# A change to a kernel

A Trainium2 kernel in raw Bass. Each change is traced through the code before it is run; then its result is given, and at the end why.

## The inputs

From the reference program:

~~~python
D_MODEL = 1024
BATCH = 1
SEQ = 1024
DEPTH = 1
ATTN_HEADS = 4
HEAD_DIM = 64
V_DIM = 2 * HEAD_DIM
ATTN_WIDTH = ATTN_HEADS * V_DIM
QK_WIDTH = ATTN_HEADS * 2 * HEAD_DIM
POOL_WINDOWS = (2, 4, 8, 16)
POOL_GROUPS = len(POOL_WINDOWS)
POOL_GROUP_DIM = 128
POOL_WIDTH = POOL_GROUPS * POOL_GROUP_DIM
N_BRANCHES = 2
GATE_WIDTH = N_BRANCHES * D_MODEL
IN_COLS = 2 * QK_WIDTH + ATTN_WIDTH + POOL_WIDTH + GATE_WIDTH
D_FF = 4 * D_MODEL
BLOCK_Q = 128
EPS = 1e-6
NEG_BIG = -1e30
kernel_name = "hybrid_diffattn_pool_gated_block"
_drawn_inputs = setup_inputs
def setup_inputs(seed: int = 0) -> dict:
    key = jax.random.key(seed)
    ks = jax.random.split(key, 20)
    f = jnp.float32
    nrm = lambda k, shape, s: jax.random.normal(k, shape, f) * s
    return {
        "x": jax.random.normal(ks[0], (BATCH, SEQ, D_MODEL), f),
        "norm1_g": 1.0 + nrm(ks[1], (DEPTH, D_MODEL), 0.1),
        "w_in": nrm(ks[2], (DEPTH, D_MODEL, IN_COLS), D_MODEL ** -0.5),
        "b_gate": nrm(ks[3], (DEPTH, GATE_WIDTH), 0.1),
        "q_norm_g": 1.0 + nrm(ks[4], (DEPTH, HEAD_DIM), 0.1),
        "k_norm_g": 1.0 + nrm(ks[5], (DEPTH, HEAD_DIM), 0.1),
        "lam_params": nrm(ks[6], (DEPTH, 4, HEAD_DIM), 0.1),
        "subln_g": 1.0 + nrm(ks[7], (DEPTH, V_DIM), 0.1),
        "pool_w": nrm(ks[8], (DEPTH, POOL_GROUPS, POOL_GROUP_DIM, POOL_GROUP_DIM), POOL_GROUP_DIM ** -0.5),
        "pool_scale": 1.0 + nrm(ks[9], (DEPTH, POOL_WIDTH), 0.1),
        "w_up_attn": nrm(ks[10], (DEPTH, ATTN_WIDTH, D_MODEL), ATTN_WIDTH ** -0.5),
        "w_up_pool": nrm(ks[11], (DEPTH, POOL_WIDTH, D_MODEL), POOL_WIDTH ** -0.5),
        "w_o": nrm(ks[12], (DEPTH, D_MODEL, D_MODEL), D_MODEL ** -0.5),
        "norm2_g": 1.0 + nrm(ks[13], (DEPTH, D_MODEL), 0.1),
        "w_mlp_in": nrm(ks[14], (DEPTH, D_MODEL, D_FF), D_MODEL ** -0.5),
        "w_mlp_out": nrm(ks[15], (DEPTH, D_FF, D_MODEL), D_FF ** -0.5),
    }
def setup_inputs(seed=0):
    import zlib
    import numpy as np
    out = dict(_drawn_inputs(seed))
    spreads = {}
    factors = {}
    for name, (base, spread) in spreads.items():
        noise = np.random.default_rng([zlib.crc32(name.encode()), seed]).standard_normal(out[name].shape)
        drawn = base * np.exp(spread * noise) if base else spread * noise
        out[name] = __import__('jax').numpy.asarray(drawn.astype(out[name].dtype))
    for name, factor in factors.items():
        out[name] = (out[name] * factor).astype(out[name].dtype)
    return out
~~~

## The kernel

This version passes the check below. Parts that the changes do not touch are left out, as marked.

~~~python
from contextlib import ExitStack
import concourse.bass as bass
from concourse import mybir
F32 = mybir.dt.float32
F32R = mybir.dt.float32r
ALU = mybir.AluOpType
ACT = mybir.ActivationFunctionType
AX = mybir.AxisListType
P = 128
KB = 1024
def trunk_layer(nc, x, norm1_g, w_in, b_gate, q_norm_g, k_norm_g, lam_params, subln_g,
                pool_w, pool_scale, w_up_attn, w_up_pool, w_o, norm2_g, w_mlp_in, w_mlp_out, y):
# ... lines 13 to 15 left out
    HEADS = w_up_attn.shape[1] // VDIM
# ... lines 17 to 22 left out
    T = SEQ // P
# ... lines 24 to 42 left out
    with ExitStack() as ctx:
# ... lines 44 to 241 left out
        ROWS = HEADS * T
        STEPS = ROWS // 2
        W_LAG, O_LAG, SUM_LAG, N_LAG = 2, 3, 4, 5
        ALL_ROWS = ROWS + N_LAG
        def tile_of(u):
            return u // 2 % T
        def head_of(u):
            return 2 * (u // (2 * T)) + u % 2
        def rows_at(g, lag):
            return 0 <= g - lag < ROWS
        def turns_at(g):
            return g < ROWS and g % 2 == 1 and g // 2 + 1 < STEPS
# ... lines 254 to 257 left out
        for g in range(ALL_ROWS):
            if turns_at(g):
                uses_bank(("qk", g // 2 + 1), 2)
            if rows_at(g, W_LAG):
                uses_bank(("w", g - W_LAG, 0), 1)
            if rows_at(g, W_LAG) and tile_of(g - W_LAG) >= 4:
                uses_bank(("w", g - W_LAG, 1), 1)
        def score_view(u, c):
            n = (tile_of(u) + 1) * P
            if tile_of(u) < 4:
                return bank[:, 2 * (u % 2) + c, 0:n]
            return bank[:, 2 * c:2 * c + 2, :].rearrange("p a b -> p (a b)")[:, 0:n]
        def last_w(u):
            return TB_USE["w", u, int(tile_of(u) >= 4)]
# ... lines 272 to 408 left out
        def _(sp):
# ... lines 410 to 428 left out
            def store_attn(u):
                h, t = head_of(u), tile_of(u)
                sp.wait_ge(out_free, u + N_LAG - O_LAG + 1)
# ... lines 432 to 461 left out
            for g in range(ROWS // 2 + N_LAG):
# ... lines 463 to 708 left out
        def _(pool):
# ... lines 710 to 752 left out
            for g in range(ALL_ROWS):
                if rows_at(g, SUM_LAG):
                    output_scale((g - SUM_LAG) % 4, g - SUM_LAG)
                if g < ROWS and g % 2 == 0 and 2 <= g // 2 + 1 < STEPS:
# ... lines 757 to 773 left out
        def _(act):
            def split_hi(number, r, loads, slot, used=None, used_n=0, width=BLOCK):
                act.wait_ge(raw_in[r], 16 * loads)
                if used is not None:
                    wait(act, used, used_n)
                nc.scalar.activation(slot[0][:, 0:width], raw[r][:, 0:width], ACT.Copy).then_inc(w_hi, 1)
            def x_square(t):
                act.wait_ge(x_in[t % 4], 16 * (t // 4 + 1))
                wait(act, x_squared, t)
                nc.scalar.activation(square1[:], x_tile[t % 4][:], ACT.Square,
                                     accum_out=x_ss[:, t:t + 1]).then_inc(x_squared, 1)
            def x_hi(t, bs=(0, 1)):
                for b in bs:
                    act.wait_ge(xT_full, 2 * t + b + 1)
                    nc.scalar.activation(featT[0][:, 4 * b:4 * b + 4, t * P:(t + 1) * P],
                                         k4(bank[:, x_bank(t, b), :], 4), ACT.Copy).then_inc(xT_hi, 1)
            def qk_take(n):
                act.wait_ge(qk_full, n + 1)
                wait(act, qk_summed, n)
                nc.scalar.activation(qk_square[n > 1][:].rearrange("p a b -> p (a b)"), bank[:, qk_bank(n), :],
                                     ACT.Square).then_inc(qk_squared, 1)
                if n > 1:
                    act.wait_ge(tb_full, TB_USE["qk", n - 2])
                nc.scalar.activation(qk_row[n % 2][:], bank[:, qk_bank(n), :], ACT.Copy).then_inc(qk_taken, 1)
            def qk_hi(n):
                act.wait_ge(tb_full, TB_USE["qk", n])
                if n == 0:
                    act.wait_ge(col_ready, 3)
                rows = slice(n % T * P, (n % T + 1) * P)
                nc.scalar.activation(qT[n % 2][0][:], k4(bank[:, TB, 0:2 * P], 2), ACT.Copy).then_inc(tb_hi, 1)
                nc.scalar.activation(kT[0][:, :, rows], k4(bank[:, TB, 2 * P:4 * P], 2), ACT.Copy,
                                     scale=k_scale).then_inc(tb_hi, 1)
            def take_pool(b):
                act.wait_ge(pooled_full, b + 1)
                nc.scalar.activation(xpT[:, GROUPS - 1 - b // 2, HALVES[b % 2]], bank[:, POOLED, :],
                                     ACT.Copy).then_inc(pooled_taken, 1)
            def exponential(c, u):
                n = (tile_of(u) + 1) * P
                act.wait_ge(max_ready, 2 * u + c + 1)
                wait(act, w_tok_ready, u)
                nc.scalar.activation(prob[c][:, 0:n], score_view(u, c),
                                     ACT.Exp, bias=neg_max[u % 2][:, c:c + 1],
                                     accum_out=exp_sum[u % 2][:, c:c + 1]).then_inc(exp_ready, 1)
            def weights_hi(u, c):
                n = min(tile_of(u) + 1, 4) if c == 0 else tile_of(u) - 3
                act.wait_ge(tb_full, TB_USE["w", u, c])
                wait(act, out_full, u)
                nc.scalar.activation(wT[c][0][:, 0:n, :], k4(bank[:, TB, 0:n * P], n), ACT.Copy).then_inc(tb_hi, 1)
            def output_norm(u):
                act.wait_ge(a_scaled, u + 1)
                nc.scalar.activation(attn_norm[u % 2][:], o_sum[u % 2][:], ACT.Copy,
                                     scale=a_scale[u % 2]).then_inc(a_normed, 1)
            def output_part(v):
                act.wait_ge(out_full, v + 1)
                wait(act, out_free, v)
                if v < ROWS:
                    last = nc.scalar.activation(o_part[:], bank[:, OUT, P:2 * P], ACT.Copy)
                u = v + O_LAG - N_LAG
                if u >= 0:
                    h, t = head_of(u), tile_of(u)
                    if h < 2:
                        wait(act, attn_out[u % 2], 16 * (u // 2))
                        dst = attn_kept[u % 2][:, 0, :]
                    else:
                        dst = attnT[h][0][:, t * P:(t + 1) * P]
                    last = nc.scalar.activation(dst, bank[:, OUT, 2 * P:3 * P], ACT.Copy, scale=sub_scale)
                last.then_inc(out_part, 1)
            def output_square(u):
                act.wait_ge(out_free, u + 1)
                wait(act, a_mean, u)
                wait(act, a_squared, u)
                nc.scalar.activation(o_square[:], o_sum[u % 2][:], ACT.Square, scale=recip[u % 8][:, 0:1],
                                     accum_out=a_ss).then_inc(a_squared, 1)
            def qk_weights_hi(h2, piece):
                r = piece if h2 == 0 else piece % 2
                loads = 3 if h2 == 0 else 6 + 2 * (piece // 2)
                used = () if h2 == 0 else (qk_full, T)
                split_hi(qk_w(h2, piece), r, loads, slots[piece], *used)
            def pool_weights_hi(g):
                if g == 0:
                    act.wait_ge(w_ready, qk_w(0, 3))
# ... lines 855 to 862 stand in the diff
                    if not odd and 2 <= s + 1 < STEPS:
                        qk_take(s + 1)
                    if turns_at(g):
                        qk_hi(s + 1)
                if g in POOL_W_ROWS:
                    pool_weights_hi(POOL_W_ROWS.index(g) + 1)
                if g in (12, 13):
                    qk_weights_hi(1, 2 * g - 24)
                    qk_weights_hi(1, 2 * g - 23)
                if g in FIRST_W_ROWS:
                    for p in range(4):
                        if FIRST_W_ROWS[p] == g:
                            split_hi(FIRST_W + p, p, RAW_LOADS[p], slots[p], qk_full, STEPS)
                if g in LATE_ROWS:
                    for p in range(4, GP):
                        if LATE_ROWS[p - 4] == g:
                            late_weights(p)
                if rows_at(g, W_LAG):
                    weights_hi(g - W_LAG, 0)
                if g < ROWS:
                    exponential(0, g)
                if rows_at(g, O_LAG) or rows_at(g, N_LAG):
# ... lines 885 to 890 stand in the diff
                    output_square(g - O_LAG)
                if g in POOL_ROWS:
                    take_pool(POOL_ROWS.index(g))
                if g == ROWS:
                    keep_first(2)
                    c11_sigmoid(0)
                if g == ROWS + 1:
                    c11_sigmoid(1)
                if g == ROWS + 2:
                    keep_first(4)
                    side_round(1)
                    c11_sigmoid(2)
                if g == ROWS + 3:
                    c11_sigmoid(3)
                    side_round(2)
                if g == ROWS + 4:
                    keep_first(6)
                    c11_sigmoid(4)
                    keep_first(7)
                    gate_w_round(0, G5)
            def v_w_hi(i):
                act.wait_ge(raw_in[i], 16)
                nc.scalar.activation(v_w[0][:, 2 * i:2 * i + 2, :], k4(raw[i][:], 2), ACT.Copy).then_inc(w_hi, 1)
            def v_hi_part(t):
                act.wait_ge(v_full, t + 1)
                nc.scalar.activation(v_tok[:, :, t, 0, :], k4(bank[:, v_bank(t), :], HEADS), ACT.Copy).then_inc(v_hi, 1)
            act.dma_start(g_one[:], norm1_g).then_inc(g_in, 16)
            act.wait_ge(x0_in, 16)
            nc.scalar.activation(square1[:, LOW], x_tile[0][:, LOW], ACT.Square, scale=float(D) ** -0.5, accum_out=x_ss_half)
            act.wait_ge(x_in[0], 16)
            nc.scalar.activation(square1[:, HIGH], x_tile[0][:, HIGH], ACT.Square, scale=float(D) ** -0.5,
                                 accum_out=x_ss[:, 0:1]).then_inc(x_squared, 1)
            def g1_copy(i):
                act.wait_ge(vec_full, i + 1)
                nc.scalar.activation(g1_row[:, HALVES[i]], bank[:, (TB, OUT)[i], :], ACT.Copy).then_inc(g1_ready, 1)
            v_w_hi(0)
            x_hi(0, (0,))
            v_w_hi(1)
            x_hi(0, (1,))
            g1_copy(0)
            x_square(1)
            g1_copy(1)
            v_w_hi(2)
            v_w_hi(3)
            x_hi(1)
            x_square(2)
            for t in range(T):
                if 0 < t < T - 1:
                    x_hi(t + 1)
                if t + 3 < T:
                    x_square(t + 3)
                v_hi_part(t)
                if t in (2, 3):
                    qk_weights_hi(0, 2 * t - 4)
                    qk_weights_hi(0, 2 * t - 3)
                if t == 4:
                    act.wait_ge(lam_step, 2)
                    nc.scalar.activation(lam_exp, lam_sum, ACT.Exp).then_inc(lam_exped, 1)
                if t in (5, 6):
                    qk_take(t - 5)
                if t == 6:
                    pool_weights_hi(0)
            qk_hi(0)
            def keep_first(p):
                act.wait_ge(first_done, first_number(p, 0))
                if p == 0:
                    act.wait_ge(tb_full, TB_USE["qk", STEPS - 2])
                elif p == GP - 1:
                    act.wait_ge(out_free, ROWS + 2)
                else:
                    act.wait_ge(tile_out[0], 16 * p)
                nc.scalar.activation(out_tile[out_pair(p)][:], bank[:, first_bank(p), :], ACT.Copy).then_inc(first_kept, 1)
            def c11_sigmoid(p):
                act.wait_ge(first_done, first_number(p, 1))
                if p == GP - 1:
                    act.wait_ge(out_full, ROWS + 2)
                elif p > 0:
                    act.wait_ge(tile_out[1], 16 * p)
                nc.scalar.activation(out_tile[out_pair(p) + 1][:], bank[:, first_bank(p), :], ACT.Sigmoid,
                                     bias=col[:, BG + 2 * p:BG + 2 * p + 1]).then_inc(c11_gate, 1)
# ... lines 971 to 1178 left out
        def _(dve):
# ... lines 1180 to 1192 left out
                    dve.wait_ge(xT_hi, 2 * t + b + 1)
                    dst = (slice(None), slice(4 * b, 4 * b + 4), slice(t * P, (t + 1) * P))
                    nc.vector.tensor_tensor(featT[1][dst], k4(bank[:, x_bank(t, b), :], 4), featT[0][dst],
                                            ALU.subtract).then_inc(xT_split, 1)
            def vectors():
                dve.wait_ge(vec_in, 16 * 8)
                pairs = lam_in[:].rearrange("p (a b) c -> p a b c", b=2)
                nc.vector.tensor_tensor(lam_prod[:], pairs[:, :, 0, :], pairs[:, :, 1, :], ALU.mult).then_inc(lam_step, 1)
                dve.wait_ge(lam_step, 1)
                nc.vector.tensor_reduce(lam_sum, lam_prod[:], AX.X, ALU.add).then_inc(lam_step, 1)
                dve.wait_ge(lam_exped, 1)
                nc.vector.tensor_tensor(lam_diff, lam_exp[:, 1:2], lam_exp[:, 0:1], ALU.subtract).then_inc(lam_step, 1)
                dve.wait_ge(lam_step, 3)
                nc.vector.tensor_scalar(neg_lam, lam_diff, -LAMBDA_INIT, None, ALU.add).then_inc(lam_step, 1)
                dve.wait_ge(lam_step, 4)
                dve.wait_ge(vec_full, 3)
                nc.vector.tensor_copy(col[:], bank[:, OUT, 0:N_ROWS]).then_inc(col_ready, 1)
                dve.wait_ge(col_ready, 1)
                nc.vector.scalar_tensor_tensor(k_scale, col[:, QG:QG + 1], float(HEAD) ** -0.5, col[:, KG:KG + 1],
                                               ALU.mult, ALU.mult).then_inc(col_ready, 1)
                nc.vector.tensor_scalar(sub_scale, col[:, SG:SG + 1], 1.0 - LAMBDA_INIT, None,
                                        ALU.mult).then_inc(col_ready, 1)
                dve.wait_ge(col_ready, 3)
            def qk_sum(n):
                dve.wait_ge(qk_squared, n + 1)
                nc.vector.tensor_reduce(qk_ss[n % 2], qk_square[n > 1][:], AX.X, ALU.add).then_inc(qk_summed, 1)
            def qk_norm(n):
                dve.wait_ge(qk_inv, n + 1)
                dve.wait_ge(qk_taken, n + 1)
                rows = qk_row[n % 2][:].rearrange("p (g c) -> p g c", c=HEAD)
                nc.vector.tensor_tensor(rows, rows, qk_rstd[n % 2].unsqueeze(2).to_broadcast([P, 8, HEAD]),
                                        ALU.mult).then_inc(qk_normed, 1)
            def qk_lo(n):
                rows = slice(n % T * P, (n % T + 1) * P)
                dve.wait_ge(tb_hi, TB_HI["qk", n])
                nc.vector.tensor_tensor(qT[n % 2][1][:], k4(bank[:, TB, 0:2 * P], 2), qT[n % 2][0][:], ALU.subtract)
                nc.vector.scalar_tensor_tensor(kT[1][:, :, rows], k4(bank[:, TB, 2 * P:4 * P], 2), k_scale,
                                               kT[0][:, :, rows], ALU.mult, ALU.subtract).then_inc(tb_free, 1)
            def weights_lo(u, c):
                n = min(tile_of(u) + 1, 4) if c == 0 else tile_of(u) - 3
                dve.wait_ge(tb_hi, TB_HI["w", u, c])
                nc.vector.tensor_tensor(wT[c][1][:, 0:n, :], k4(bank[:, TB, 0:n * P], n), wT[c][0][:, 0:n, :],
                                        ALU.subtract).then_inc(tb_free, 1)
            def mask_diagonal(u):
                t = tile_of(u)
                dve.wait_ge(score_full, 2 * u + 2)
                if u == 0:
                    dve.wait_ge(const_ready, 2)
                cols = slice(t % 4 * P, (t % 4 + 1) * P)
                diagonal = bank[:, 1:4:2, cols] if t >= 4 else bank[:, 2 * (u % 2):2 * (u % 2) + 2, cols]
                nc.vector.tensor_tensor(diagonal, diagonal, mask[:].unsqueeze(1).to_broadcast([P, 2, P]),
                                        ALU.add).then_inc(masked, 1)
            def row_max(c, u):
                dve.wait_ge(masked, u + 1)
                nc.vector.tensor_reduce(neg_max[u % 2][:, c:c + 1],
                                        score_view(u, c), AX.X, ALU.max, negate=True).then_inc(max_ready, 1)
            def coefficients(u):
                dve.wait_ge(exp_ready, 2 * u + 2)
                nc.vector.reciprocal(recip[u % 8], exp_sum[u % 2]).then_inc(coef_step, 1)
                dve.wait_ge(coef_step, 2 * u + 1)
                nc.vector.scalar_tensor_tensor(coef, exp_sum[u % 2][:, 0:1], neg_lam, recip[u % 8][:, 1:2],
                                               ALU.mult, ALU.mult).then_inc(coef_step, 1)
            def weights(u):
                n = (tile_of(u) + 1) * P
                dve.wait_ge(coef_step, 2 * u + 2)
                if u > 1:
                    dve.wait_ge(tb_full, last_w(u - 2))
                nc.vector.scalar_tensor_tensor(w_tok[u % 2][:, 0:n], prob[1][:, 0:n], coef, prob[0][:, 0:n],
                                               ALU.mult, ALU.add).then_inc(w_tok_ready, 1)
            def output_sum(v):
                dve.wait_ge(out_part, v + 1)
                if v < ROWS:
                    last = nc.vector.tensor_tensor(o_sum[v % 2][:], bank[:, OUT, 0:P], o_part[:], ALU.add)
                u = v + O_LAG - N_LAG
                if u >= 0:
                    h, t = head_of(u), tile_of(u)
                    cols = slice(t * P, (t + 1) * P)
                    hi, lo = ((attn_kept[u % 2][:, 0, :], attn_kept[u % 2][:, 1, :]) if h < 2 else
                              (attnT[h][0][:, cols], attnT[h][1][:, cols]))
                    last = nc.vector.scalar_tensor_tensor(lo, bank[:, OUT, 2 * P:3 * P], sub_scale, hi, ALU.mult, ALU.subtract)
# ... lines 1273 to 1280 stand in the diff
                    qk_sum(s + 1)
                if g in POOL_W_ROWS:
                    n = POOL_W_ROWS.index(g) + 1
                    split_lo(x_w(n), n % 2, x_slot)
                if g in (12, 13):
                    split_lo(qk_w(1, 2 * g - 24), 0, slots[2 * g - 24])
                    split_lo(qk_w(1, 2 * g - 23), 1, slots[2 * g - 23])
                if g in FIRST_W_ROWS:
                    for p in range(4):
                        if FIRST_W_ROWS[p] == g:
                            split_lo(FIRST_W + p, p, slots[p])
                if g in LATE_ROWS:
                    for p in range(4, GP):
                        if LATE_ROWS[p - 4] == g:
                            late_rest(p)
                if g < ROWS:
                    mask_diagonal(g)
                    row_max(0, g)
                    row_max(1, g)
                if rows_at(g, W_LAG):
                    weights_lo(g - W_LAG, 0)
                if rows_at(g, O_LAG) or rows_at(g, N_LAG):
                    output_sum(g - O_LAG)
                if g < ROWS:
# ... lines 1305 to 1311 stand in the diff
                if g == ROWS + 3:
                    side_rest(1)
                    side_add(7)
                if g == ROWS + 4:
                    side_rest(2)
                    gate_w_add(0, 0)
                    gate_w_add(0, 1)
            for i in range(16):
                nc.vector.memset(count_inv[:, i:i + 1], 1.0 / (i + 1))
            def x_norm_first(i):
                half = HALVES[i]
                dve.wait_ge(vec_full, i + 1)
                dve.wait_ge(x_inv, 1)
                nc.vector.scalar_tensor_tensor(h_row[0][:, half], x_tile[0][:, half], x_rstd[:, 0:1],
                                               bank[:, (TB, OUT)[i], :], ALU.mult, ALU.mult).then_inc(h_ready, 1)
            def v_w_lo(i):
                dve.wait_ge(w_hi, i + 1)
                cut = (slice(None), slice(2 * i, 2 * i + 2))
                nc.vector.tensor_tensor(v_w[1][cut], k4(raw[i][:], 2), v_w[0][cut], ALU.subtract).then_inc(w_ready, 1)
            def v_lo_part(t):
                dve.wait_ge(v_hi, t + 1)
                nc.vector.tensor_tensor(v_tok[:, :, t, 1, :], k4(bank[:, v_bank(t), :], HEADS), v_tok[:, :, t, 0, :],
                                        ALU.subtract).then_inc(v_ready, 1)
            x_norm_first(0)
            x_norm_first(1)
            v_w_lo(0)
            x_lo(0)
            v_w_lo(1)
            x_norm(1)
            v_w_lo(2)
            x_lo(1)
            v_w_lo(3)
            for t in range(T):
                if 0 < t < T - 1:
                    x_lo(t + 1)
                if t + 2 < T:
                    x_norm(t + 2)
                v_lo_part(t)
                if t == 4:
                    vectors()
                if t in (2, 3):
                    split_lo(qk_w(0, 2 * t - 4), 2 * t - 4, slots[2 * t - 4])
                    split_lo(qk_w(0, 2 * t - 3), 2 * t - 3, slots[2 * t - 3])
                if t == 6:
                    qk_norm(0)
                if t in (5, 6):
                    qk_sum(t - 5)
                if t == 6:
                    split_lo(x_w(0), 0, x_slot)
            qk_norm(1)
            qk_lo(0)
            step = [0]
            def pool_wait():
                dve.wait_ge(pool_step, step[0])
            def pool_inc(ins):
                step[0] += 1
                ins.then_inc(pool_step, 1)
            def sums(g):
                if g == 0:
                    dve.wait_ge(gate_done, MIXER0)
                src = xpT[:, g, :]
                for i in range(g + 1):
                    sh = 1 << i
                    dst = window[g] if i == g else window[2]
                    pool_inc(nc.vector.tensor_copy(dst[:, 0:sh], src[:, 0:sh]))
                    pool_inc(nc.vector.tensor_tensor(dst[:, sh:], src[:, sh:], src[:, 0:SEQ - sh], ALU.add))
                    pool_wait()
                    src = dst
            def means(g):
                w = 2 << g
                src = window_of(g)
                if g in POOL_GROUPS:
                    dve.wait_ge(wide_step, wide_steps[g] + 6)
                if g == 3:
                    last = wide_window[g][0]
                    pool_inc(nc.vector.tensor_copy(src[:, 0:8], last[:, 0:8]))
                    pool_inc(nc.vector.tensor_tensor(src[:, 8:], last[:, 8:], last[:, 0:SEQ - 8], ALU.add))
                    pool_wait()
                if g not in POOL_GROUPS:
                    sums(g)
# ... lines 1392 to 1409 left out
            def side_add(n):
# ... lines 1411 to 1413 left out
                if n == 1:
                    dve.wait_ge(score_full, 2 * ROWS)
                    mm = nc.vector.tensor_tensor(sum_22[:], h[:, bottom, HIGH], l[:, bottom, HIGH], ALU.add)
                elif n == 2:
                    dve.wait_ge(w_tok_ready, ROWS)
# ... lines 1419 to 1428 left out
                elif n == 6:
                    dve.wait_ge(tb_full, last_w(ROWS - 1))
# ... lines 1431 to 1855 left out
        def _(pe):
# ... lines 1857 to 1920 left out
            def weights_transpose(u, c):
                n = min(tile_of(u) + 1, 4) if c == 0 else tile_of(u) - 3
# ... lines 1923 to 1928 left out
            def first_product(n, step):
# ... lines 1930 to 1932 left out
                if step == 0 and i == 0:
                    pe.wait_ge(w_ready, FIRST_W + p)
                    pe.wait_ge(*((qk_taken, STEPS), (pooled_taken, 2 * GROUPS), (exp_ready, 2 * ROWS - 1),
                                 (exp_ready, 2 * ROWS - 1), (exp_ready, 2 * ROWS), (exp_ready, 2 * ROWS),
# ... lines 1937 to 1966 left out
            def outputs(v):
                h, t = head_of(v), tile_of(v)
# ... lines 1969 to 1971 left out
                if v < ROWS:
                    pe.wait_ge(tb_free, TB_USE["w", v, 0])
                for k in range(t + 1 if v < ROWS else 0):
# ... lines 1975 to 1981 left out
                u = v + O_LAG - N_LAG
# ... lines 1983 to 1986 left out
            def attend(g):
                parts = fill_of(g) if g < ROWS else [("first", KD * (g - ROWS + 2) + k) for k in range(KD)]
# ... lines 1989 to 1993 left out
                else:
                    if g < ROWS and (g % 2 == 0 or tile_of(g) >= 4):
                        scores(g)
                        if tile_of(g) < 4:
                            scores(g + 1)
                    early = 2 if turns_at(g) and tile_of(g) == 0 else 0
# ... lines 2000 to 2002 left out
                    middle = 2 if turns_at(g) else 0 if g < ROWS else 4
                    fill(parts[early:middle])
                if rows_at(g, O_LAG) or rows_at(g, N_LAG):
                    outputs(g - O_LAG)
                if rows_at(g, W_LAG):
                    weights_transpose(g - W_LAG, 0)
                fill(parts[middle:])
                if rows_at(g, W_LAG) and tile_of(g - W_LAG) >= 4:
                    weights_transpose(g - W_LAG, 1)
# ... lines 2012 to 2070 left out
            def gate_product(p, j):
# ... lines 2072 to 2077 left out
                else:
                    free, value = ((c11_gate, 2), (c11_gate, 1), (tb_free, len(TB_USE)), (out_free, ROWS + 2),
# ... lines 2080 to 2098 left out
            def attn_up(d):
                if d == 0:
                    pe.wait_ge(attn_in, 64)
                    pe.wait_ge(out_free, ROWS + 2)
# ... lines 2103 to 2118 left out
            for n in range(2 * (ALL_ROWS - ROWS) + 4, 2 * GP):
# ... lines 2120 to 2255 left out
~~~

## The check

Each version is built for the chip and then run in the instruction-level simulator with its race detector on. The run must end, and the outputs must be finite and agree with the reference within bounds. A version can fail by a data race, a semaphore race, a deadlock, NaN or inf, wrong values, a read of memory that it has not written, or a refusal by the build. The simulator fills memory that was never written with NaN and refuses most reads of bytes that still belong to an earlier tile. The race detector takes semaphore waits and drains, with what follows from them, as order. Queue order serves between TensorE's matmuls and transposes, except in the row-tile case below; on another engine it does not order a compute instruction's write after an earlier compute instruction's read, whatever the distance. It also counts as data races, when nothing orders them, two engines on one PSUM bank and 32-partition quadrant, reads included; two matmuls from different row tiles of one tiling mode into one bank and quadrant; and two Pool instructions in which different Q7 cores both read or both write the same 16 partitions, the cores being counted from each operand's start partition. A wait on an engine's compute instruction covers its earlier compute instructions. Most reads of SBUF or PSUM bytes last written under another tensor's name are refused, padding included.

## Change 1, to the kernel above

~~~diff
--- before.py
+++ after.py
@@ -855,8 +855,6 @@
                 split_hi(x_w(g), g % 2, (4, 4, 9, 9)[g], x_slot, pooled_full, 2 * g)
             def attend(g):
                 s, odd = divmod(g, 2)
-                if rows_at(g, O_LAG) and tile_of(g - O_LAG) >= 4:
-                    weights_hi(g - O_LAG, 1)
                 if g in KEEP_ROWS:
                     keep_first(KEEP_ROWS[g])
                 if g < ROWS:
@@ -885,6 +883,8 @@
                     output_part(g - O_LAG)
                 if g < ROWS:
                     exponential(1, g)
+                if rows_at(g, W_LAG) and tile_of(g - W_LAG) >= 4:
+                    weights_hi(g - W_LAG, 1)
                 if rows_at(g, SUM_LAG):
                     output_norm(g - SUM_LAG)
                 if rows_at(g, O_LAG):
@@ -1273,8 +1273,6 @@
                 last.then_inc(out_free, 1)
             def attend(g):
                 s, odd = divmod(g, 2)
-                if rows_at(g, O_LAG) and tile_of(g - O_LAG) >= 4:
-                    weights_lo(g - O_LAG, 1)
                 if turns_at(g):
                     qk_lo(s + 1)
                 if not odd and 2 <= s + 1 < STEPS:
@@ -1305,7 +1303,11 @@
                     if not odd and 2 <= s + 1 < STEPS:
                         qk_norm(s + 1)
                     coefficients(g)
+                if rows_at(g, W_LAG) and tile_of(g - W_LAG) >= 4:
+                    weights_lo(g - W_LAG, 1)
                     weights(g)
+                if g >= ROWS and rows_at(g, W_LAG):
+                    weights_lo(g - W_LAG, 1)
                 if g in (ROWS, ROWS + 1, ROWS + 2):
                     side_add(2 * (g - ROWS) + 1)
                     side_add(2 * (g - ROWS) + 2)
~~~

### Trace

1. Hunks in order.
   - ScalarE `attend`, top: removes `weights_hi(g - O_LAG, 1)`. This read bank `TB`, wrote `wT[1][0]`, and raised `tb_hi`.
   - ScalarE `attend`, after `exponential(1, g)`: adds `weights_hi(g - W_LAG, 1)`, so the same row is served one trip earlier.
   - VectorE `attend`, top: removes `weights_lo(g - O_LAG, 1)`, which read bank `TB`, wrote `wT[1][1]`, and raised `tb_free`.
   - VectorE `attend`, after `coefficients(g)`: adds `weights_lo(g - W_LAG, 1)` under a new `if`, then the unchanged line `weights(g)`, then a second `if` for `g >= ROWS`. This touches `w_tok`, `w_tok_ready`, `wT[1][1]` and `tb_free`.

2. Constants. `T = 1024 // 128 = 8`, `HEADS = 512 // 128 = 4`, so `ROWS = 32` and `STEPS = 16`. `W_LAG = 2`, `O_LAG = 3`, `ALL_ROWS = 37`. `tile_of(u) = u // 2 % 8`, so tiles of 4 and above are rows 8 to 15 and 24 to 31.

3. ScalarE move. First moved call: at g = 10, `weights_hi(8, 1)` waits `tb_full` at `TB_USE["w", 8, 1]`. TensorE issues `weights_transpose(8, 1)` at the end of its own trip g = 10. Does that transpose need anything that ScalarE does only later in trip 10? TensorE's `outputs(7)` precedes it and needs `tb_free` for row 7. The scores of row 10 also precede it. `out_full` for row 7 comes from trip-10 work, and the `wait(act, out_full, 8)` in `weights_hi` is met by `outputs(7)`. No cycle shows in the printed lines of this move, though some TensorE lines are left out.

4. Bank `TB` order. The table counts uses per trip as `qk`, then `("w", g - W_LAG, 0)`, then `("w", g - W_LAG, 1)`. The new ScalarE order within a trip is `qk_hi`, `weights_hi(.., 0)`, `weights_hi(.., 1)`, which agrees with the table.

5. VectorE hunk, read by indentation. Before, `weights(g)` stood at the depth of `coefficients(g)`, inside `if g < ROWS:`. Now the new line `if rows_at(g, W_LAG) and tile_of(g - W_LAG) >= 4:` stands between them at the outer depth. Both `weights_lo(g - W_LAG, 1)` and `weights(g)` form its body. Which trips still call `weights(g)`?
   - g = 0, 1: `rows_at` is false, so no call.
   - g = 2 to 9: `tile_of(0..7)` is 0 to 3, so no call.
   - g = 10 to 17: called.
   - g = 18 to 25: rows 16 to 23 have tiles 0 to 3, so no call.
   - g = 26 to 33: called, with 32 and 33 past the last row.

6. Who waits on the missing work? `weights(u)` holds the only printed increment of `w_tok_ready`. ScalarE's `exponential(c, u)` has `wait(act, w_tok_ready, u)`.
   - Trip 0: `exponential(0, 0)` and `exponential(1, 0)` wait for 0 and proceed, and `exp_ready` reaches 2. VectorE runs `coefficients(0)`, whose `exp_ready` wait of 2 is met, and `coef_step` reaches 2. `weights(0)` is not issued, so `w_tok_ready` stays 0.
   - Trip 1: `exponential(0, 1)` waits for `w_tok_ready` at 1. ScalarE stops there.
   - VectorE in trip 1 runs the mask and both maxima, then `coefficients(1)` waits for `exp_ready` at 4. The value is 2, so VectorE stops.

7. Could a later increment release it? The first surviving call is `weights(10)`, behind `coefficients(1)` on VectorE's in-order queue. It cannot be reached until ScalarE passes its wait for 1, which is a closed cycle. `side_add(2)` waits for `w_tok_ready` at 32, which shows the count is meant to be one per row.

8. Does anything fail before the stall? The moved halves first act at g = 10, so nothing new touches `TB` or `wT` in trips 0 and 1. The instructions that do run there are those of the passing version.

9. Remaining place: the tail. At g = 32 and 33, the tiles of rows 30 and 31 are 7. Both the first `if` and the `g >= ROWS` one fire, giving `weights_lo(30, 1)` and `weights_lo(31, 1)` twice, with surplus `tb_free` increments. `weights(32)` and `weights(33)` are also issued, waiting for `coef_step` at 66 and 68. With 32 rows the printed `coefficients` gives at most 64, a second hang. The build accesses stay inside existing shapes, since `tile_of(32)` is 0 and `tile_of(33)` is 0.

10. Weighing. The stall at row 1 is certain on every schedule: ScalarE waits for `w_tok_ready` at 1, while VectorE waits for `exp_ready` at 4 and no longer issues `weights(0)`. The doubled tail calls and the `coef_step` wait lie beyond it and are never met. The forecast is a deadlock.

Verdict before the run: it deadlocks (chance of passing: 2 in 100).

### Result

The version deadlocked.

~~~text
DeadlockException: Deadlock detected!
simulate(): machine quiescent with 31 timeline(s) still parked — deadlock:
  core 0 I-1097: parked on SemWait { wait: SyncWait { sync_type: semaphore, id: 162, ant_name: Some("qk_summed"), wait_mode: sem_ge_imm, wait_value: Some(3), wait_reg: None }, receive_overhead_ns: 35 }
  core 0 I-1596: parked on SemWait { wait: SyncWait { sync_type: semaphore, id: 176, ant_name: Some("w_tok_ready"), wait_mode: sem_ge_imm, wait_value: Some(1), wait_reg: None }, receive_overhead_ns: 8 }
  core 0 I-329: parked on SemWait { wait: SyncWait { sync_type: semaphore, id: 179, ant_name: Some("out_free"), wait_mode: sem_ge_imm, wait_value: Some(3), wait_reg: None }, receive_overhead_ns: 0 }
  core 0 I-3976: parked on SemWait { wait: SyncWait { sync_type: semaphore, id: 174, ant_name: Some("exp_ready"), wait_mode: sem_ge_imm, wait_value: Some(4), wait_reg: None }, receive_overhead_ns: 7 }
[cut]
~~~

## Trying a fix

Steps 5 to 7 found it. ScalarE's `exponential(0, 1)` is parked on `w_tok_ready` at 1; VectorE's `coefficients(1)` on `exp_ready` at 4. `out_free` at 3 is SP's `store_attn(0)`, downstream. The patch also mends step 9's doubled tail calls.

~~~diff
--- before.py
+++ after.py
@@ -1306,7 +1306,6 @@
                 if rows_at(g, W_LAG) and tile_of(g - W_LAG) >= 4:
                     weights_lo(g - W_LAG, 1)
+                if g < ROWS:
                     weights(g)
-                if g >= ROWS and rows_at(g, W_LAG):
-                    weights_lo(g - W_LAG, 1)
                 if g in (ROWS, ROWS + 1, ROWS + 2):
                     side_add(2 * (g - ROWS) + 1)
~~~

`weights(g)` again runs once for each of the 32 rows, and each upper half gets one `weights_lo`, tail included, so `tb_free` matches the bank count. Both engines keep the early service, whose transpose in trip g needs only `w_tok_ready` at g - 1 and `tb_free` for the use of bank `TB` before it. The remaining risk is a left-out TensorE fill before that transpose that waits for ScalarE work now behind `weights_hi(g - W_LAG, 1)`, such as `take_pool`. That seems unlikely. Chance of passing: 82 in 100.

The patched version passed the check.

The printed code now issues one `weights(g)` per row and one `weights_lo` per upper half, and the passing run agrees with that; the patched version was not run on a chip. The patch cures the fault and keeps both early halves, with `weights_lo(g - W_LAG, 1)` ahead of `weights(g)`. No other printed place needs mending. The forecast's "needs only `w_tok_ready` at g - 1" guesses at left-out waits of `weights_transpose`. Naming `store_attn(0)` fits its printed arithmetic, but other waits on `out_free` may be left out.

## Why change 1 failed

The deciding rule comes from the code: each row's exponential needs the previous row's weights, so `weights(g)` must be issued for every row. Before the change its place under `if g < ROWS:` ensured that. The cycle is in the kernel's own semaphores, and the Trainium skill's page on debugging hangs names unsatisfiable waits as a cause, so a chip would hang too (not run).

The trace in hindsight. The forecast was right, and by the real cause. Steps 5 and 6 decided it and hold.

Step 9 is false in "with surplus `tb_free` increments": at g = 32 `weights(32)` stands before the second `weights_lo(30, 1)` and waits for `coef_step` at 66, while 32 rows give 64, so no surplus increment would land. Its second hang is real in the code, not run, and absent from the patched version.

Step 3 rested partly on left-out TensorE lines. The failing run stops before g = 10 and does not test the moved halves; the patched version keeps them, which settles that doubt for the simulator.

To carry over. When a change inserts a new `if` between two calls of an unrolled loop body, list for which trips the call after it is still issued, and compare that count with every wait on the semaphore it raises.
